# A change to a kernel

A Trainium2 kernel in raw Bass. Each change is traced through the code before it is run; then its result is given, and at the end why.

## The inputs

From the reference program:

~~~python
D_MODEL = 1024
BATCH = 1
SEQ = 256
DEPTH = 4
N_MIXERS = 3
Q_BLOCK = 128
RMS_EPS = 1e-6
SB_HEADS = 16
SB_HEAD_DIM = D_MODEL // SB_HEADS
S5_GROUP = 16
S5_GROUPS = D_MODEL // S5_GROUP
S5_STATE = 64
S5_DT_MIN = 1e-3
S5_DT_MAX = 1e-1
MLA_HEADS = 16
MLA_NOPE = 64
MLA_ROPE = 32
MLA_V = 64
MLA_Q_RANK = 384
MLA_KV_RANK = 256
ROPE_THETA = 10000.0
D_FF = 2816
N_EXPERTS = 8
TOP_K = 2
D_FF_EXPERT = 1408
N_SB = (DEPTH + 2) // 3
N_S5 = (DEPTH + 1) // 3
N_MLA = DEPTH // 3
N_DENSE = (DEPTH + 1) // 2
N_MOE = DEPTH // 2
kernel_name = 'hybrid_stickbreak_s5_mla_moe_trunk'
~~~

The reference program's inputs, by name, type and shape:

~~~text
x: float32 [1, 256, 1024]
norm_mix: float32 [4, 1024]
norm_ffn: float32 [4, 1024]
final_norm: float32 [1024]
sb_w_qkv: float32 [2, 1024, 3072]
sb_w_o: float32 [2, 1024, 1024]
s5_lambda_re: float32 [1, 64, 64]
s5_lambda_im: float32 [1, 64, 64]
s5_log_dt: float32 [1, 64]
s5_b_re: float32 [1, 64, 64, 16]
s5_b_im: float32 [1, 64, 64, 16]
s5_c_re: float32 [1, 64, 16, 64]
s5_c_im: float32 [1, 64, 16, 64]
s5_d: float32 [1, 1024]
s5_w_glu: float32 [1, 1024, 2048]
mla_w_in: float32 [1, 1024, 672]
mla_q_norm: float32 [1, 384]
mla_w_q_b: float32 [1, 384, 1536]
mla_kv_norm: float32 [1, 256]
mla_w_kv_b: float32 [1, 256, 2048]
mla_w_o: float32 [1, 1024, 1024]
ffn_w_gate_up: float32 [2, 1024, 5632]
ffn_w_down: float32 [2, 2816, 1024]
moe_w_router: float32 [2, 1024, 8]
moe_b_router: float32 [2, 8]
moe_w_gate_up: float32 [2, 8, 1024, 2816]
moe_w_down: float32 [2, 8, 1408, 1024]
~~~

## The kernel

This version passes the check below. Parts that the changes do not touch are left out, as marked.

~~~python
from contextlib import ExitStack
import numpy as np
import concourse.bass as bass
from concourse import mybir
F32 = mybir.dt.float32
F32R = mybir.dt.float32r
U32 = mybir.dt.uint32
I32 = mybir.dt.int32
ALU = mybir.AluOpType
ACT = mybir.ActivationFunctionType
AX = mybir.AxisListType
P = 128
D = 1024
L = 256
TT = L // P
KC = D // P
# ... lines 17 to 50 left out
    half = ROPE // 2
# ... lines 52 to 83 left out
def weight_pieces():
    pieces = []
    base = {}
# ... lines 87 to 97 left out
    def mark(name):
        base[name] = len(pieces)
    DCOLS = widths(D)
    def add_sb(a):
        mark(f"sb{a}")
        for i in range(3):
            add_cols("sb_w_qkv", (a,), D, [(i * D + c, w) for c, w in DCOLS])
        add_cols("sb_w_o", (a,), D, DCOLS)
# ... lines 106 to 115 left out
    for c0, cw in DCOLS:
# ... lines 117 to 120 left out
    for half in range(2):
        add_cols("mla_w_q_b", (0,), QR, [(half * 768, 768)])
        add_cols("mla_w_kv_b", (0,), KVR, [(half * 1024, 1024)])
    add_cols("mla_w_o", (0,), D, DCOLS)
# ... lines 125 to 127 left out
    return pieces, base
# ... lines 129 to 138 left out
def hybrid_trunk(nc, consts, gain_cols, w_all, x_in, norm_mix, norm_ffn, final_norm, lam_re_in, lam_im_in,
                 log_dt_in, s5_bc, s5_skip, mla_q_norm, mla_kv_norm, w_router,
                 b_router, moe_w_gate_up, moe_w_down, out):
    pieces, base = weight_pieces()
    DCOLS = widths(D)
# ... lines 144 to 147 left out
    with ExitStack() as ctx:
# ... lines 149 to 151 left out
        def sem(name):
            sems[name] = ctx.enter_context(nc.semaphore(name))
            return sems[name]
        PS = ctx.enter_context(nc.psum_tensor("PS", [P, 8, 512], F32))
# ... lines 156 to 200 left out
                    ("pp", [P, 2, 2, L], F32), ("y1", [P, 2, 512], F32), ("dd", [P, 2, P], F32), ("yt", [P, 2, L], F32),
                    ("sgl", [P, TT, W], F32), ("prod", [P, TT, W], F32),
                    ("pad_s5", [P, 3 * KB], F32),
                    ("decay", [P, 2, 4, L // 4], F32), ("kb", [P, 2, 4, P], F32), ("xx", [P, 2, 2, 4, L // 4], F32))
        s5g = s5m
        mo = stage(H, ("hh", [P, TT, D], F32R), ("hl", [P, TT, D], F32R),
                   ("gt", [P, D], F32), ("msg", [P, W], F32), ("mact", [P, W], F32),
                   ("mhi0", [P, W], F32R), ("mhi1", [P, W], F32R),
                   ("mlo0", [P, W], F32R), ("mlo1", [P, W], F32R),
                   ("pick", [P, TT, P], F32R), ("put", [P, TT, P], F32R),
                   ("yhi", [P, D], F32R), ("ylo", [P, D], F32R),
                   ("wr", [P, KC, NE], F32), ("wrh", [P, KC, NE], F32R), ("wrl", [P, KC, NE], F32R),
                   ("lg", [P, TT, NE], F32), ("top", [P, TT, NE], F32), ("topi", [P, TT, NE], U32),
                   ("topf", [P, TT, NE], F32), ("oh", [P, TT, 2, NE], F32), ("sel", [P, TT, NE], F32),
                   ("gw", [P, TT, 4], F32), ("route", [P, NE, 3, TT], F32), ("rb", [P, NE], F32), ("cmx", [P, 1], F32), ("lgt", [NE, L], F32),
                   ("cur", [P, 2, TT], F32), ("curg", [P, TT], F32), ("ysb", [P, D], F32),
                   ("rk", [P, TT, 2], F32), ("off", [P, TT, 2], F32), ("offi", [P, TT, 2], I32),
                   ("use", [P, TT, 2], F32), ("gy", [P, TT, 2], F32))
        h = mo["h"]
        fetched = stage(("pad_yg", [P, TT, D], F32), ("yg", [P, 2 * TT, D], F32))
        ov = stage(("pad_ov", [P, 8 * KB], F32), ("oT", [P, KC, P], F32), ("owg", [P, KC, P], F32),
                   ("owu", [P, KC, P], F32), ("owd", [P, D], F32), ("osilu", [P, P], F32), ("oact", [P, P], F32),
                   ("oy", [P, D], F32), ("opick", [P, TT, P], F32), ("oput", [P, TT, P], F32))
        ml = stage(("cn", [P, TT, QR + KVR + ROPE], F32), ("pad_ml", [P, 11 * KB - TT * (QR + KVR + ROPE)], F32),
                   ("mg", [P, QR + KVR], F32), ("pad_ml2", [P, 5 * KB - QR - KVR], F32),
                   ("kTm", [QH, HEADS, L], F32), ("vm", [P, TT, D], F32),
                   ("qt", [P, TT, HEADS // 2 * QH], F32), ("rt", [P, 4 * TT * HEADS // 2 * 16], F32),
                   ("pad_ml3", [P, 3 * KB], F32), ("st", [P, 12], F32), ("nm", [P, 4, 2], F32), ("mx", [P, 4, 2], F32),
                   ("sm", [P, HEADS, 2], F32), ("ri", [P, 2, 4], F32))
        mlb = stage(("qTm", [QH, HEADS, L], F32), ("pad_mlb", [P, 24 * KB], F32),
                    ("pb0", [P, 384], F32), ("pb1", [P, 384], F32), ("pb2", [P, 384], F32), ("pb3", [P, 384], F32),
                    ("pt0", [P, 384], F32), ("pt1", [P, 384], F32), ("ot", [P, 2, TT, 256], F32))
        ml.update({k: v for k, v in mlb.items()})
        tabs = nc.dram_tensor("s5_tables", [KC, P, SLOT], F32, kind="Internal").ap()
        y_mem = nc.dram_tensor("expert_rows", [(NE - 1) * P, D], F32, kind="Internal").ap()
        afd = nc.dram_tensor("s5_rows_af", [ST, 8, P], F32, kind="Internal").ap()
        raw_in = [sem(f"raw_in{i}") for i in range(RAW)]
        hi_done = sem("hi_done")
        lo_done = sem("lo_done")
        w_used = sem("w_used")
        x_in_s = [sem(f"x_in{t}") for t in range(TT)]
        cst_in, cst2_in, cols_in = sem("cst_in"), sem("cst2_in"), sem("cols_in")
        gain_in = sem("gain_in")
        x_up, x_most = sem("x_up"), sem("x_most")
        first_hi, first_lo = sem("first_hi"), sem("first_lo")
        rs_diag, rs_bc = sem("rs_diag"), sem("rs_bc")
        chain_v, chain_g = sem("chain_v"), sem("chain_g")
        nrm_sq, nrm_ms, nrm_rs, nrm_h = sem("nrm_sq"), sem("nrm_ms"), sem("nrm_rs"), sem("nrm_h")
        nrm_tp, nrm_hi, nrm_lo = sem("nrm_tp"), sem("nrm_hi"), sem("nrm_lo")
        out_s = sem("out_s")
        CHAIN_V = [0]
        def split3(pe, o, st, mv, start, stop):
            (sh, sl), (mh, mlw) = st, mv
            pe.matmul(o, sh, mlw, start=start, stop=False, skip_group_check=True)
            pe.matmul(o, sl, mh, start=False, stop=False, skip_group_check=True)
            return pe.matmul(o, sh, mh, start=False, stop=stop, skip_group_check=True)
        def wpiece(p, k, w):
            v = [q[p % SPL][:, 0:k * w].rearrange("p (k w) -> p k w", k=k) for q in (whi, wlo)]
            return v[0], v[1]
        def at(pair, *ix):
            return pair[0][ix], pair[1][ix]
        TAB0 = base["s5"] + RAW - 1
        assert KC % RAW == 0
        def table(c):
            return raw[(TAB0 + c) % RAW]
        def table_in(eng, c):
            eng.wait_ge(raw_in[(TAB0 + c) % RAW], 16 * ((TAB0 + c) // RAW + 1))
        def psize(p0):
            return pieces[p0][3] // P * pieces[p0][5]
        def load_piece(sp, p0, de=0):
            if TAB0 <= p0 < base["moe0"]:
                sp.wait_ge(s5_o, p0 + 1 - TAB0 + KC - RAW)
            elif p0 >= RAW:
                sp.wait_ge(lo_done, p0 - RAW + 1 + MOE_PIECES * de)
            n = psize(p0)
            src = w_all[p0] if type(de) is int else \
                w_all[bass.ds(p0 + MOE_PIECES * de, 1)].rearrange("a p n -> (a p) n")
            sp.dma_start(raw[p0 % RAW][:, 0:n], src[:, 0:n]).then_inc(raw_in[p0 % RAW], 16)
        def split_hi(act, p0, de=0):
            if p0 >= NP:
                return
            n = psize(p0)
            act.wait_ge(raw_in[p0 % RAW], 16 * (p0 // RAW + 1 + (KC // RAW if p0 >= TAB0 else 0))
                        + 16 * (MOE_PIECES // RAW) * de)
            if p0 >= SPL:
                act.wait_ge(w_used, p0 - SPL + 1 + MOE_PIECES * de)
            act.activation(whi[p0 % SPL][:, 0:n], raw[p0 % RAW][:, 0:n], ACT.Copy).then_inc(hi_done, 1)
# ... lines 288 to 314 left out
        def sp_program(sp):
# ... lines 316 to 319 left out
            for p0 in range(base["s5"] + RAW - 1):
# ... lines 321 to 323 left out
                if p0 == base["sb0"] + 8 + SPL + RAW:
                    s5_taps_load(sp, 0)
                    s5_powers_load(sp, 0)
                if p0 == base["sb0"] + 9 + SPL + RAW:
                    s5_taps_store(sp, 0)
                    s5_taps_load(sp, 1)
                    s5_powers_store(sp, 0)
                    s5_powers_load(sp, 1)
                for c in range(1, KC):
                    if p0 == base["dense0"] + (ND["d", c - 3] if c >= 3 else ND["g", c - 1]) + SPL + RAW:
                        s5_powers_store(sp, c)
                        if c + 1 < KC:
                            s5_powers_load(sp, c + 1)
                    if p0 == base["dense0"] + ND["u", c - 1] + SPL + RAW:
                        s5_taps_store(sp, c)
                        if c + 1 < KC:
                            s5_taps_load(sp, c + 1)
            s5_loads(sp)
            for p0 in range(base["s5"] + RAW - 1, base["moe0"]):
                load_piece(sp, p0)
            sp.wait_ge(s5_o, KC)
            moe_loads(sp, 0)
            for p0 in range(base["mla"], base["moe1"]):
                load_piece(sp, p0)
            moe_loads(sp, 1)
            for t in range(TT):
                sp.wait_ge(nrm_h, TT * WHOLE[8] + t + 1)
                sp.dma_start(out[0].rearrange("(t p) d -> t p d", p=P)[t], h[:, t, :]).then_inc(out_s, 16)
            sp.wait_ge(out_s, 16 * TT)
        def moe_loads(sp, m):
            b = base[f"moe{m}"]
            with sp.Fori(0, NE) as e:
                for s in range(MOE_PIECES):
                    load_piece(sp, b + s, e)
        def x_ready(eng, n, t):
            if n == 0:
                eng.wait_ge(x_in_s[t], 16)
            else:
                eng.wait_ge(x_up, TT * (n - 1) + t + 1)
        STAGES = ["sb0", "dense0", "s5", "moe0", "mla", "dense1", "sb1", "moe1"]
        def held_back(n, count):
            return range(base[STAGES[n]] + SPL - count, base[STAGES[n]] + SPL) if 1 <= n < 8 else ()
        WHOLE = {2: 0, 3: 1, 7: 2, 8: 3}
        TURNS = [8, 8, 4, 4, 8, 8, 8, 4]
        TP0 = [sum(TURNS[:n]) for n in range(8)]
        LO0 = [TP0[n] - (4 if n > 2 else 0) for n in range(8)]
        MOST = {1: 1, 2: 2, 5: 3, 6: 4, 7: 5}
        AFTER_PROJ = ((6, 0), (7, 0), (2, 0), (3, 0), (6, 1), (7, 1), (4, 0), (5, 0))
        CHUNK_AT = {0: ((0, 0), (1, 0), (2, 0), (3, 0), (7, 0), (4, 0), (5, 0), (6, 0)),
                    1: AFTER_PROJ, 5: AFTER_PROJ,
                    4: ((4, 0), (5, 0), (6, 0), (7, 0), (2, 0), (3, 0), (4, 1), (5, 1)),
                    6: ((0, 0), (1, 0), (2, 0), (3, 0), (0, 1), (1, 1), (2, 1), (3, 1))}
        def chunk(n, k):
            bank, half = CHUNK_AT[n][k]
            return PS[:, bank, half * L:half * L + L]
        def gain_of(n, k):
            return gain_t[:, n * KC + k:n * KC + k + 1]
        def turn_x(pe, n, ks):
            for k in ks:
                bank, half = CHUNK_AT[n][k]
                if half and n in (4, 6):
                    pe.wait_ge(nrm_lo, LO0[n] + CHUNK_AT[n].index((bank, 0)) + 1)
                for t in range(TT):
                    i = pe.transpose(PS[:, bank, half * L + t * P:half * L + (t + 1) * P],
                                     x[:, t, k * P:(k + 1) * P], ident)
                i.then_inc(nrm_tp, 1)
        def rows_sq(act, n):
            for t in range(TT):
                x_ready(act, n, t)
                act.activation(h[:, t, :], x[:, t, :], ACT.Square, accum_out=stat[:, 0, t:t + 1])\
                    .then_inc(nrm_sq, 1)
        def norm_act(act, n):
            if n not in WHOLE:
                if n == 0:
                    act.wait_ge(cols_in, 16)
                for k in range(KC):
                    act.wait_ge(nrm_tp, TP0[n] + k + 1)
                    if k == 0 and n in (1, 5):
                        act.wait_ge(w_used, base[STAGES[n]])
                    if n in (1, 5) and CHUNK_AT[n][k][1]:
                        act.wait_ge(nrm_lo, LO0[n] + k - 4 + 1)
                    act.activation(hT_hi[:, k, :], chunk(n, k), ACT.Copy, scale=gain_of(n, k)).then_inc(nrm_hi, 1)
                if n == 0:
                    split_first_hi(act)
                if n == 6:
                    split_hi(act, base["sb1"] + 1)
                rows_sq(act, n)
                for p0 in held_back(n, 1):
                    split_hi(act, p0)
                return
            rows_sq(act, n)
            for p0 in held_back(n, 2 if n == 2 else 1):
                split_hi(act, p0)
            if n == 8:
                return
            if n in (3, 7):
                act.wait_ge(m_wr, 32 * (n // 4 + 1))
                act.activation(mo["wrh"][:], mo["wr"][:], ACT.Copy).then_inc(m_hi, 1)
            for j in range(4):
                act.wait_ge(nrm_tp, TP0[n] + j + 1)
                if n == 2:
                    act.activation(s5m["hTf"][:, 2 * j:2 * j + 2, :].rearrange("p k l -> p (k l)"), PS[:, j, :],
                                   ACT.Copy).then_inc(nrm_hi, 1)
                else:
                    act.activation(hT_hi[:, 2 * j:2 * j + 2, :].rearrange("p k l -> p (k l)"), PS[:, j, :],
                                   ACT.Copy).then_inc(nrm_hi, 1)
        def mean_sq(dve, n):
            for t in range(TT):
                dve.wait_ge(nrm_sq, TT * n + t + 1)
                dve.tensor_scalar(stat[:, 1, t:t + 1], stat[:, 0, t:t + 1], 1.0 / D, EPS, ALU.mult, ALU.add)\
                    .then_inc(nrm_ms, 1)
        def norm_dve(dve, n):
            if n not in WHOLE:
                for k in range(KC):
                    dve.wait_ge(nrm_hi, TP0[n] + k + 1)
                    dve.scalar_tensor_tensor(out=hT_lo[:, k, :], in0=chunk(n, k), scalar=gain_of(n, k),
                                             in1=hT_hi[:, k, :].bitcast(F32), op0=ALU.mult, op1=ALU.subtract)\
                        .then_inc(nrm_lo, 1)
                if n == 0:
                    split_first_lo(dve)
                mean_sq(dve, n)
                if n in (0, 6):
                    for t in range(TT):
                        dve.wait_ge(nrm_rs, TT * n + t + 1)
                        dve.tensor_scalar(RS_DIAG[:, t, :], ident, stat[:, 2, t:t + 1], None, ALU.mult)\
# ... lines 449 to 453 left out
            for t in range(TT):
                dve.wait_ge(nrm_rs, TT * n + t + 1)
                if t == 0:
                    dve.wait_ge(gain_in, 16 * (WHOLE[n] + 1))
# ... lines 458 to 463 left out
            for j in range(4 if n not in (2, 8) else 0):
                dve.wait_ge(nrm_hi, TP0[n] + j + 1)
                v = slice(2 * j, 2 * j + 2)
                dve.tensor_tensor(hT_lo[:, v, :].rearrange("p k l -> p (k l)"), PS[:, j, :],
                                  hT_hi[:, v, :].rearrange("p k l -> p (k l)").bitcast(F32), ALU.subtract)\
                    .then_inc(nrm_lo, 1)
# ... lines 470 to 472 left out
        def norm_pool(pool, n):
# ... lines 474 to 479 left out
            if n in (2, 7):
                pool.wait_ge(nrm_h, TT * (WHOLE[n] + 1))
                pool.dma_start(gain[:], gain_src(n + 1)).then_inc(gain_in, 16)
        def gain_after_sb(pool, a, n):
            pool.wait_ge(at_q, PAIRS * (a + 1))
            pool.wait_ge(at_k, PAIRS * (a + 1))
            pool.dma_start(gain[:], gain_src(n)).then_inc(gain_in, 16)
        def keep_warm(pe, bank, count):
            for _ in range(count):
                pe.matmul(PS[:, bank, :], ident, cst[:, C_IOTA:C_IOTA + 512], start=True, stop=True,
                          skip_group_check=True)
        WARM_BANK = (None, 7, 0, 4, 0, 7, 0, 7, None)
        def norm_pe(pe, n):
            if n == 0:
                pe.wait_ge(cst_in, 16)
                for t in range(TT):
                    pe.wait_ge(x_in_s[t], 16)
                    for k in range(KC):
                        bank = CHUNK_AT[0][k][0]
                        i = pe.transpose(PS[:, bank, t * P:(t + 1) * P], x[:, t, k * P:(k + 1) * P], ident)
                        if t == TT - 1:
                            i.then_inc(nrm_tp, 1)
                return
            if n == 4:
                keep_warm(pe, WARM_BANK[n], 4)
                for t in range(TT):
                    x_ready(pe, n, t)
                turn_x(pe, n, range(KC))
                return
            if n == 3:
                pe.wait_ge(s5_pr, 2)
            keep_warm(pe, WARM_BANK[n], 4)
            for t in range(TT):
                pe.wait_ge(nrm_h, TT * WHOLE[n] + t + 1)
                for k in range(KC):
                    o = (k % 2) * L + t * P
                    i = pe.transpose(PS[:, k // 2, o:o + P], h[:, t, k * P:(k + 1) * P], ident)
                    if t == TT - 1 and k % 2:
                        i.then_inc(nrm_tp, 1)
            keep_warm(pe, 7, 2)
        def hT_ready(pe, n, k=KC - 1):
            pe.wait_ge(nrm_lo, LO0[n] + (k // 2 if n in WHOLE else k) + 1)
# ... lines 522 to 528 stand in the diff
                piece_ready(pe, p)
                wp = wpiece(p, KC, w)
                for t in range(TT):
                    for k in range(KC):
                        if i == 0 and t == 0:
# ... lines 534 to 542 stand in the diff
                dve.wait_ge(w_used, b0 + i + 1)
                for t in range(TT):
                    ins = dve.tensor_tensor(x[:, t, c0:c0 + w], x[:, t, c0:c0 + w], PS[:, 2 * i + t, 0:w], ALU.add)
                    if i == len(DCOLS) - 1:
                        ins.then_inc(x_up, 1)
                    elif i == len(DCOLS) - 2 and t == TT - 1:
                        ins.then_inc(x_most, 1)
                if i < len(DCOLS) - 2:
                    split_lo(dve, b0 + i + SPL)
                    if between:
                        between()
        def proj_act(act, b0):
            for i in range(len(DCOLS) - 1):
                split_hi(act, b0 + i + SPL)
        at_q, at_k, at_va, at_vd = sem("at_q"), sem("at_k"), sem("at_va"), sem("at_vd")
        at_z, at_self, at_l, at_sp, at_m = (sem("at_z"), sem("at_self"), sem("at_l"),
                                                sem("at_sp"), sem("at_m"))
        at_c, at_w, at_wm, at_pv, at_oh, at_ol = (sem("at_c"), sem("at_w"), sem("at_wm"), sem("at_pv"),
                                                  sem("at_oh"), sem("at_ol"))
        NB = D // P
        QT, KT, VV = att["qT"], att["kT"], att["vv"]
        AZ, SP_, PW = [att["az0"], att["az1"]], [att["sp0"], att["sp1"]], [att["pw0"], att["pw1"]]
        QKB = ((4, 5, 6), (7, 2, 3))
        QKW = [w // P for _, w in DCOLS]
        def qk_bank(n, c):
            return PS[:, QKB[n % 2][c], 0:L]
        def zpair(i):
            return PS[:, 2 * (i % 3):2 * (i % 3) + 2, 0:384]
        RS_DIAG, RS_ROW = att["az0"][:, :, 0:P], gain[:, 0:L]
        def first_columns(pe, p, norm):
            wp = wpiece(p, KC, W)
            def part(c, ks):
                for k in ks:
                    last = split3(pe, qk_bank(0, c), at(wp, slice(None), k, slice(c * P, (c + 1) * P)),
                                  at((hT_hi, hT_lo), slice(None), k, slice(None)), k == 0, k == KC - 1)
                return last
            if norm == 0:
                hT_ready(pe, norm)
                pe.wait_ge(first_lo, 1)
                for c in range(QKW[0]):
                    part(c, range(4))
                piece_ready(pe, p)
            else:
                piece_ready(pe, p)
                hT_ready(pe, norm, 3)
                part(0, range(4))
                x_ready(pe, norm, 0)
                part(1, range(4))
                late_turns(pe, norm)
                part(2, range(4))
            for c in range(QKW[0]):
                for k in range(4, KC):
                    if c == 0:
                        hT_ready(pe, norm, k)
                    last = part(c, (k,))
            last.then_inc(w_used, 1)
            if norm == 0:
                pe.wait_ge(cst2_in, 16)
            for t in range(TT):
                pe.wait_ge(rs_diag, 2 * (norm // 6) + t + 1)
                last = pe.matmul(PS[:, 0, t * P:(t + 1) * P], ones, RS_DIAG[:, t, :], start=(t == 0), stop=(t == TT - 1),
                                 skip_group_check=True)
            last.then_inc(rs_bc, 1)
        def sb_pe(pe, a, n):
            b0 = base[f"sb{a}"]
            norm = n
            for s in range(2):
                for i, (c0, w) in enumerate(DCOLS):
                    p = b0 + 3 * s + i
                    wp = wpiece(p, KC, w)
                    n = 3 * s + i
                    if n == 0:
                        first_columns(pe, p, norm)
                        continue
                    piece_ready(pe, p)
                    if n in (2, 3, 4):
                        pe.wait_ge(at_q, NB * a + sum(QKW[:n - 1]))
                    elif n == 5:
                        pe.wait_ge(at_k, NB * a + QKW[0])
                    for c in range(w // P):
                        for k in range(KC):
                            last = split3(pe, qk_bank(n, c), at(wp, slice(None), k, slice(c * P, (c + 1) * P)),
                                          at((hT_hi, hT_lo), slice(None), k, slice(None)), k == 0, k == KC - 1)
                    last.then_inc(w_used, 1)
            for i, (c0, w) in enumerate(DCOLS):
                p = b0 + 6 + i
                piece_ready(pe, p)
                wp = wpiece(p, KC, w)
                if i == 1:
                    pe.wait_ge(at_k, NB * (a + 1))
                if i == 2:
                    pe.wait_ge(at_va, 3 * a + 1)
                    pe.wait_ge(at_vd, 3 * a + 1)
                for t in range(TT):
# ... lines 637 to 640 left out
                last.then_inc(w_used, 1)
# ... lines 642 to 693 left out
            proj_pe(pe, b0 + 9, lambda k: pe.wait_ge(at_ol, PAIRS * a + k + 1), norm + 1)
        def sb_act(act, a, n):
            b0 = base[f"sb{a}"]
            for i, (c0, w) in enumerate(DCOLS):
# ... lines 698 to 701 left out
            for i, (c0, w) in enumerate(DCOLS):
                act.wait_ge(w_used, b0 + 6 + i + 1)
# ... lines 704 to 729 left out
        def sb_dve(dve, a, n):
            b0 = base[f"sb{a}"]
            def link(ins):
                CHAIN_V[0] += 1
                ins.then_inc(chain_v, 1)
# ... lines 735 to 737 left out
            for i, (c0, w) in enumerate(DCOLS):
                dve.wait_ge(w_used, b0 + i + 1)
# ... lines 740 to 744 left out
            for i, (c0, w) in enumerate(DCOLS):
                dve.wait_ge(w_used, b0 + 3 + i + 1)
# ... lines 747 to 750 left out
            for i, (c0, w) in enumerate(DCOLS):
                dve.wait_ge(w_used, b0 + 6 + i + 1)
# ... lines 753 to 764 left out
                    dve.wait_ge(at_oh, PAIRS * a + k + 1)
                    dve.tensor_tensor(hT_lo[:, k, :], PS[:, 6 + k % 2, 0:L], hT_hi[:, k, :].bitcast(F32),
                                      ALU.subtract).then_inc(at_ol, 1)
                if a == 0 and i >= 2:
                    s5_turns_dve(dve, i - 2)
            if a == 0:
                s5_taps_dve(dve, 0)
                proj_dve(dve, b0 + 9, lambda: s5_powers_dve(dve, 0))
            else:
                proj_dve(dve, b0 + 9)
        def sb_pool(pool, a, n):
            def strict(t):
                for j in range(2):
                    v = t[:, j, :].rearrange("p (c q) -> p c q", q=P)[:, 0:3:2, :]
                    last = pool.affine_select(out=v, in_=v, compare_op=ALU.is_gt, fill=0.0, base=0,
                                              pattern=[[0, 2], [1, P]], channel_multiplier=-1)
                return last
            for i in range(PAIRS + 1):
                if i < PAIRS:
                    pool.wait_ge(at_sp, PAIRS * a + i + 1)
                    strict(SP_[i % 2]).then_inc(at_m, 1)
                if i >= 1:
                    pool.wait_ge(at_w, PAIRS * a + i)
                    strict(PW[(i - 1) % 2]).then_inc(at_wm, 1)
        f_silu, f_mul, f_tp, f_hi, f_lo = sem("f_silu"), sem("f_mul"), sem("f_tp"), sem("f_hi"), sem("f_lo")
        f_down = sem("f_down")
        JD = len(GU_D)
        AHI, ALO = [ff["ahi0"], ff["ahi1"]], [ff["alo0"], ff["alo1"]]
        def numbered(n):
            return {key: s for s, key in enumerate(ffn_order(n))}
        ND, NX = numbered(JD), numbered(len(GU_E))
        def turn_at(j):
            return (4 if j == 1 else 2) * 512
        def dense_pe(pe, f, n):
            b0 = base[f"dense{f}"]
            def gate_or_up(kind, j):
                p, w = b0 + ND[kind, j], GU_D[j][1]
                piece_ready(pe, p)
                wp = wpiece(p, KC, w)
                bank = 0 if kind == "g" else 2
                by_chunk = kind == "g" and j == 0
# ... lines 806 to 812 stand in the diff
                                  at((hT_hi, hT_lo), slice(None), k, slice(t * P, (t + 1) * P)),
                                  at(wp, slice(None), k, slice(None)), k == 0, k == KC - 1)
                last.then_inc(w_used, 1)
            def last_downs():
                for half in range(2):
                    for t in range(TT):
                        for i in (JD - 2, JD - 1):
                            p, kc = b0 + ND["d", i], GU_D[i][1] // P
                            if half == 0 and t == 0:
                                piece_ready(pe, p)
                                pe.wait_ge(f_lo, JD * f + i + 1)
                            wp = wpiece(p, kc, D)
                            for c in range(kc):
                                s = slice(c * L + t * P, c * L + (t + 1) * P)
                                last = split3(pe, PS[:, 4 + 2 * t + half, :], (AHI[i % 2][:, s], ALO[i % 2][:, s]),
                                              at(wp, slice(None), c, slice(half * 512, half * 512 + 512)),
                                              False, i == JD - 1 and c == kc - 1)
                            if half == 1 and t == TT - 1:
# ... lines 831 to 839 stand in the diff
                        pe.wait_ge(f_silu, JD * f + j)
                    gate_or_up("g", j)
                if 1 <= j <= JD:
                    pe.wait_ge(f_mul, JD * f + j)
                    for c in range(GU_D[j - 1][1] // P):
                        for t in range(TT):
                            o = turn_at(j) + c * L + t * P
                            last = pe.transpose(psf[:, o:o + P], ff["act"][:, t, c * P:(c + 1) * P], ident)
                    last.then_inc(f_tp, 1)
                if j == JD + 1:
                    last_downs()
                elif 2 <= j < JD:
                    i = j - 2
                    p, kc = b0 + ND["d", i], GU_D[i][1] // P
                    piece_ready(pe, p)
                    pe.wait_ge(f_lo, JD * f + i + 1)
                    wp = wpiece(p, kc, D)
                    for t in range(TT):
                        for half in range(2):
                            for c in range(kc):
                                s = slice(c * L + t * P, c * L + (t + 1) * P)
                                last = split3(pe, PS[:, 4 + 2 * t + half, :], (AHI[i % 2][:, s], ALO[i % 2][:, s]),
                                              at(wp, slice(None), c, slice(half * 512, half * 512 + 512)),
                                              i == 0 and c == 0, False)
                    last.then_inc(w_used, 1)
                if j < JD:
                    if j >= 2:
                        pe.wait_ge(f_lo, JD * f + j)
                    gate_or_up("u", j)
        def dense_act(act, f, n):
            b0 = base[f"dense{f}"]
            for j in range(JD + 2):
                if j < JD:
                    p, w = b0 + ND["g", j], GU_D[j][1]
                    act.wait_ge(w_used, p + 1)
                    if j >= 1:
                        act.wait_ge(f_mul, JD * f + j)
                    else:
                        act.wait_ge(nrm_rs, TT * (n + 1))
                    for t in range(TT):
                        i = act.activation(ff["sg"][:, t, 0:w], PS[:, t, 0:w], ACT.Silu, scale=stat[:, 2, t:t + 1])
# ... lines 881 to 885 left out
                    act.activation(AHI[(j - 1) % 2][:, 0:m], psf[:, turn_at(j):turn_at(j) + m], ACT.Copy)\
                        .then_inc(f_hi, 1)
                if 2 <= j < JD:
                    split_hi(act, b0 + ND["d", j - 2] + SPL)
                if j < JD:
                    split_hi(act, b0 + ND["u", j] + SPL)
        def dense_dve(dve, f, n):
            b0 = base[f"dense{f}"]
            for j in range(JD + 2):
                if 1 <= j <= JD:
                    m = GU_D[j - 1][1] // P * L
                    if j < JD:
                        split_lo(dve, b0 + ND["g", j] + SPL)
                    dve.wait_ge(f_hi, JD * f + j)
                    dve.tensor_tensor(ALO[(j - 1) % 2][:, 0:m], psf[:, turn_at(j):turn_at(j) + m],
                                      AHI[(j - 1) % 2][:, 0:m].bitcast(F32), ALU.subtract).then_inc(f_lo, 1)
                elif j == 0:
                    split_lo(dve, b0 + ND["g", j] + SPL)
                if 2 <= j < JD:
                    split_lo(dve, b0 + ND["d", j - 2] + SPL)
                if j < JD:
                    if f == 0 and j + 1 < KC:
                        s5_powers_dve(dve, j + 1)
                    p, w = b0 + ND["u", j], GU_D[j][1]
                    dve.wait_ge(w_used, p + 1)
                    dve.wait_ge(f_silu, JD * f + j + 1)
                    for t in range(TT):
                        i = dve.scalar_tensor_tensor(out=ff["act"][:, t, 0:w], in0=PS[:, 2 + t, 0:w],
                                                     scalar=stat[:, 2, t:t + 1], in1=ff["sg"][:, t, 0:w],
                                                     op0=ALU.mult, op1=ALU.mult)
                    i.then_inc(f_mul, 1)
                    split_lo(dve, p + SPL)
                    if f == 0 and j + 1 < KC:
                        s5_taps_dve(dve, j + 1)
            for half in range(2):
                c = slice(half * 512, half * 512 + 512)
                for t in range(TT):
                    if (half, t) == (1, TT - 1):
                        dve.wait_ge(w_used, b0 + 3 * JD)
                    else:
                        dve.wait_ge(f_down, 3 * f + 2 * half + t + 1)
                    i = dve.tensor_tensor(x[:, t, c], x[:, t, c], PS[:, 4 + 2 * t + half, :], ALU.add)
                    if half == 1:
                        i.then_inc(x_up, 1)
                    elif t == TT - 1:
                        i.then_inc(x_most, 1)
        s5_ld, s5_a, s5_g, s5_rows, s5_parT, s5_parE = (sem("s5_ld"), sem("s5_a"), sem("s5_g"), sem("s5_rows"),
                                                        sem("s5_parT"), sem("s5_parE"))
        s5_rd, s5_af, s5_bs = sem("s5_rd"), sem("s5_af"), [sem("s5_bs0"), sem("s5_bs1")]
        s5_pa, s5_gp, s5_gd, s5_dec = sem("s5_pa"), sem("s5_gp"), sem("s5_gd"), sem("s5_dec")
        s5_gw, s5_ww, s5_cn = sem("s5_gw"), sem("s5_ww"), sem("s5_cn")
        s5_tw = [sem("s5_tw0"), sem("s5_tw1")]
        s5_in, s5_m, s5_x, s5_o, s5_y1, s5_k, s5_ke, s5_dd = (
            sem("s5_in"), sem("s5_m"), sem("s5_x"), sem("s5_o"), sem("s5_y1"), sem("s5_k"), sem("s5_ke"), sem("s5_dd"))
        s5_cv, s5_ac, s5_ge, s5_yh, s5_yl, s5_sg, s5_pr = (
            sem("s5_cv"), sem("s5_ac"), sem("s5_ge"), sem("s5_yh"), sem("s5_yl"), sem("s5_sg"), sem("s5_pr"))
        T_G, T_W, T_B, T_R = slice(0, 1280), slice(1280, 2304), slice(2304, 2560), slice(2560, 3072)
        def tab_g(c):
            return table(c)[:, T_G].rearrange("p (r q i o) -> p r q i o", r=4, q=2, i=5)
        def tab_b(c):
            return table(c)[:, T_B].rearrange("p (r q o) -> p r q o", r=4, q=2)
        def tab_w(c):
            return table(c)[:, T_W].rearrange("p (n q s) -> p n q s", n=4, q=2)
        def tab_r(c):
            return table(c)[:, T_R].rearrange("p (a l) -> p a l", a=2)
        R = setup["r_w"]
        r_dtb = setup["r_dt"][:].rearrange("t (g a) -> t g a", a=1).to_broadcast([ST, 2, SS])
        def row(i):
            return R[:, i, :]
        def row2(i):
            return R[:, i, :].rearrange("t (g p) -> t g p", g=2)
        LRDT, ANG, KK, RED, TMP, ABS, A_RE, A_IM, DEN, MAG, CO, SI, F_RE, F_IM = range(14)
        RG = [0]
        def glink(pool, ins):
            RG[0] += 1
            ins.then_inc(chain_g, 1)
            pool.wait_ge(chain_g, RG[0])
        def s5_setup_pool(pool):
            pool.dma_start(setup["r_lr"][:], lam_re_in[0].rearrange("(t g) p -> t (g p)", g=2)).then_inc(s5_ld, 16)
            pool.dma_start(setup["r_li"][:], lam_im_in[0].rearrange("(t g) p -> t (g p)", g=2)).then_inc(s5_ld, 16)
            pool.dma_start(setup["r_ldt"][:], log_dt_in[0].rearrange("(t g) -> t g", g=2)).then_inc(s5_ld, 16)
        def s5_setup_pool2(pool):
            lr, li = setup["r_lr"], setup["r_li"]
            g2 = lambda t: t[:].rearrange("t (g p) -> t g p", g=2)
            pool.wait_ge(cst_in, 16)
            pool.wait_ge(s5_a, 1)
            glink(pool, pool.tensor_tensor(row2(LRDT), g2(lr), r_dtb, ALU.mult))
            glink(pool, pool.tensor_tensor(row2(ANG), g2(li), r_dtb, ALU.mult))
            magic = float(1.5 * 2 ** 23)
            glink(pool, pool.tensor_scalar(row(TMP), row(ANG), 1.0 / TWO_PI, None, ALU.mult))
# ... lines 976 to 1033 left out
        def s5_turns_dve(dve, part):
# ... lines 1035 to 1039 left out
            def link(ins):
                k[0] += 1
                ins.then_inc(chain_v, 1)
# ... lines 1043 to 1051 left out
            if part == 0:
# ... lines 1053 to 1064 left out
            elif part == 1:
# ... lines 1066 to 1069 left out
            else:
                c_, s_ = (ff["ta_c"], ff["ta_s"]) if part < 5 else (ff["tb_c"], ff["tb_s"])
                n = 2 ** ((part - 2) % 3)
# ... lines 1073 to 1084 left out
                if part < 7:
# ... lines 1086 to 1146 left out
        def s5_powers_dve(dve, c):
            k = [CHAIN_V[0]]
            def link(ins):
                k[0] += 1
                ins.then_inc(chain_v, 1)
# ... lines 1152 to 1173 left out
        def s5_taps_dve(dve, c):
            k = [CHAIN_V[0]]
            def link(ins):
                k[0] += 1
                ins.then_inc(chain_v, 1)
# ... lines 1179 to 1194 left out
        def s5_pe(pe):
# ... lines 1196 to 1260 left out
            b0 = base["s5"]
            for i, (c0, w) in enumerate(DCOLS):
                for q in range(2):
# ... lines 1264 to 1275 left out
                    last.then_inc(w_used, 1)
        def s5_act(act):
# ... lines 1278 to 1307 left out
            b0 = base["s5"]
            for i, (c0, w) in enumerate(DCOLS):
                split_hi(act, b0 + 2 * i + SPL)
                act.wait_ge(w_used, b0 + 2 * i + 2)
# ... lines 1312 to 1315 left out
                if i < len(DCOLS) - 1:
                    split_hi(act, b0 + 2 * i + 1 + SPL)
        def s5_dve(dve):
            vk = [CHAIN_V[0]]
            def mark(ins):
                vk[0] += 1
                ins.then_inc(chain_v, 1)
# ... lines 1323 to 1361 left out
            def link(ins):
                dve.wait_ge(chain_v, mark(ins))
            b0 = base["s5"]
            for i, (c0, w) in enumerate(DCOLS):
                if i < len(DCOLS) - 1:
# ... lines 1367 to 1372 left out
                for t in range(TT):
                    ins = dve.tensor_tensor(x[:, t, c0:c0 + w], x[:, t, c0:c0 + w], s5g["prod"][:, t, 0:w], ALU.add)
                    if i == len(DCOLS) - 1:
                        ins.then_inc(x_up, 1)
                if i < len(DCOLS) - 1:
                    link(ins)
# ... lines 1379 to 1403 left out
        def s5_loads(sp):
            for c in range(KC):
# ... lines 1406 to 1408 left out
                if c < RAW:
                    sp.wait_ge(lo_done, base["s5"] + c)
# ... lines 1411 to 1443 left out
        def moe_split(m, e, s):
            b = base[f"moe{m}"]
            return (b + MOE_PIECES * e + s, 0) if type(e) is int else (b + s, e)
        def moe_pe(pe, m, n):
# ... lines 1448 to 1496 left out
            def expert(e, first, last_e, par):
                g = NE * m + e
                def gate_or_up(kind, j):
# ... lines 1500 to 1507 left out
                    last.then_inc(w_used, 1)
# ... lines 1509 to 1515 left out
                def down(j, between=None):
# ... lines 1517 to 1536 left out
                    last.then_inc(w_used, 1)
# ... lines 1538 to 1567 left out
        def moe_act(act, m, n):
# ... lines 1569 to 1581 left out
            def expert(e, first, last_e, par):
# ... lines 1583 to 1586 left out
                def used(kind, j):
                    p, de = moe_split(m, e, NX[kind, j])
                    act.wait_ge(w_used, p + 1 + MOE_PIECES * de)
# ... lines 1590 to 1636 left out
        def moe_dve(dve, m, n):
            mk = [CHAIN_V[0]]
            def link(ins):
                mk[0] += 1
                ins.then_inc(chain_v, 1)
# ... lines 1642 to 1730 left out
            def expert(e, first, last_e, par):
# ... lines 1732 to 1740 left out
                for j in range(JE):
# ... lines 1742 to 1748 left out
                    dve.wait_ge(w_used, p + 1 + MOE_PIECES * de)
# ... lines 1750 to 1792 left out
            for t in range(TT):
                dve.sem_inc(x_up, 1)
        def moe_pool(pool, m, n):
            for t in range(TT):
                x_ready(pool, n, t)
# ... lines 1798 to 1928 left out
        def mla_pool(pool):
            for t in range(TT):
                x_ready(pool, 4, t)
# ... lines 1932 to 1939 left out
        def mla_pe(pe):
            b0 = base["mla"]
            for q, w in enumerate((QR, KVR + ROPE)):
# ... lines 1943 to 1951 left out
                last.then_inc(w_used, 1)
# ... lines 1953 to 1962 left out
            for i in range(2):
# ... lines 1964 to 1978 left out
                last.then_inc(w_used, 1)
# ... lines 1980 to 2001 left out
                last.then_inc(w_used, 1)
# ... lines 2003 to 2062 left out
        def mla_act(act):
            b0 = base["mla"]
            act.wait_ge(nrm_sq, TT * 5)
            for q, w in enumerate((QR, KVR)):
                act.wait_ge(w_used, b0 + q + 1)
# ... lines 2068 to 2077 left out
            for i in range(2):
                act.wait_ge(w_used, b0 + 3 + 2 * i)
# ... lines 2080 to 2088 left out
                act.wait_ge(w_used, b0 + 4 + 2 * i)
# ... lines 2090 to 2095 left out
            for i in range(HEADS + 5):
                if i < HEADS:
# ... lines 2098 to 2101 left out
                    for t, (c, w) in enumerate(((0, P), (P, L))):
                        ins = act.activation(pb[:, c:c + w], PS[:, i % 3, c:c + w], ACT.Exp,
                                             bias=ml["nm"][:, i % 4, t:t + 1], scale=MLA_SCALE,
                                             accum_out=ml["sm"][:, i, t:t + 1])
                    ins.then_inc(l_p, 1)
# ... lines 2107 to 2113 left out
        def mla_dve(dve):
            b0 = base["mla"]
            st = ml["st"]
            k = [CHAIN_V[0]]
            def link(ins):
                k[0] += 1
                ins.then_inc(chain_v, 1)
# ... lines 2121 to 2162 left out
            for i in range(2):
                dve.wait_ge(w_used, b0 + 3 + 2 * i)
# ... lines 2165 to 2179 left out
                dve.wait_ge(w_used, b0 + 4 + 2 * i)
# ... lines 2181 to 2333 left out
~~~

## The check

Each version is built for the chip and then run in the instruction-level simulator with its race detector on. The run must end, and the outputs must be finite and agree with the reference within bounds. A version can fail by a data race, a semaphore race, a deadlock, NaN or inf, wrong values, a read of memory that it has not written, or a refusal by the build. The simulator fills memory that was never written with NaN and refuses most reads of bytes that still belong to an earlier tile.

## Change 1, to the kernel above

~~~diff
--- before.py
+++ after.py
@@ -522,7 +522,7 @@
         def late_turns(pe, n):
             for t in range(TT):
                 x_ready(pe, n, t)
-            turn_x(pe, n, range(4, KC) if n == 6 else range(6, KC))
+            turn_x(pe, n, range(KC))
         def proj_pe(pe, b0, ready, n):
             for i, (c0, w) in enumerate(DCOLS):
                 p = b0 + i
@@ -534,9 +534,6 @@
                             ready(k)
                         last = split3(pe, PS[:, 2 * i + t, 0:w], at((hT_hi, hT_lo), slice(None), k, slice(t * P, (t + 1) * P)),
                                       at(wp, slice(None), k, slice(None)), k == 0, k == KC - 1)
-                    if i == len(DCOLS) - 1 and t == 0 and n not in WHOLE:
-                        pe.wait_ge(x_most, MOST[n])
-                        turn_x(pe, n, range(6))
                 last.then_inc(w_used, 1)
         def proj_dve(dve, b0, between=None):
             for i, (c0, w) in enumerate(DCOLS):
@@ -806,7 +803,7 @@
                 for t, k in [(t, k) for k in range(KC) for t in range(TT)] if by_chunk else \
                         [(t, k) for t in range(TT) for k in range(KC)]:
                     if by_chunk and t == 0:
-                        if k == 2:
+                        if k == 0:
                             late_turns(pe, n)
                         hT_ready(pe, n, k)
                     last = split3(pe, PS[:, bank + t, 0:w],
@@ -831,9 +828,6 @@
                                 last.then_inc(w_used, 1)
                         if (half, t) != (1, TT - 1):
                             last.then_inc(f_down, 1)
-                        if (half, t) == (1, 0) and n + 1 == 6:
-                            pe.wait_ge(x_most, MOST[6])
-                            turn_x(pe, 6, range(4))
             for j in range(JD + 2):
                 if j < JD:
                     if j >= 1:
~~~

### Trace

1. The diff, hunk by hunk.
 - `late_turns`: `turn_x` over `range(KC)` for each n, where it was chunks 6-7, or 4-7 for n=6. It touches the PS banks of `CHUNK_AT[n]` and increments `nrm_tp`.
 - `proj_pe`: drops `pe.wait_ge(x_most, MOST[n])` and `turn_x(pe, n, range(6))`, which stood before the last `w_used` increment.
 - `gate_or_up` in `dense_pe`: `late_turns` moves from k == 2 to k == 0.
 - `last_downs`: drops the `x_most` wait and `turn_x(pe, 6, range(4))`.

2. Counts. Does `nrm_tp` still reach its targets? For n=1, `TP0[1]` is 8, and one `late_turns` gives eight increments, 9 to 16. `CHUNK_AT` order is k order, as before. For n=6, `TURNS[6]` is 8 and eight come from `late_turns`. No chunk is turned twice or omitted. `x_most` keeps its increments but loses these waiters, which blocks nobody.

3. Is x complete when n=1 turns it? `late_turns` calls `x_ready(pe, 1, t)`, so `x_up` reaches 1 and then 2. Those increments come from the last column group's adds, on the in-order VectorE queue after the other groups' adds. This is stronger than the removed `x_most` wait, and banks 2-5 have been read out by those adds. That suspicion closes.

4. Dense order at n=1: at k == 0, t == 0, `late_turns` precedes `hT_ready(pe, n, 0)`, so PE does not wait for its own later turn. Gate uses banks 0 and 1, which `AFTER_PROJ` does not name. No hang arises here.

5. Bank sharing at n=1. `AFTER_PROJ` puts chunk 0 at (6,0), chunk 1 at (7,0), chunk 4 at (6,1) and chunk 5 at (7,1). Chunks 0 and 4 therefore share bank 6 on all partitions. What keeps the write of chunk 4 away from the reads of chunk 0?
 - In `turn_x`, the guard is `if half and n in (4, 6)`, so PE does not wait for n=1.
 - In `norm_act`, at k == 0, `act.wait_ge(w_used, base[STAGES[n]])` holds ScalarE until all projection pieces are used. Earlier, `turn_x(range(6))` preceded the last of those increments on PE, and the Trainium skill's TensorE page says matmuls complete in program order. That wait therefore covered chunks 4 and 5 too.
 - After the change, the increment fires before `dense_pe` and before any turn. The wait is met early and covers no transpose.

6. First trips by hand: PE finishes chunk 0 and raises `nrm_tp` to 9. ScalarE, waiting for `TP0[1] + 0 + 1` = 9, may read bank 6, columns 0-255. PE goes on through chunks 1, 2 and 3 and writes chunk 4 into bank 6, columns 256-511, with no wait. VectorE also reads chunk 0 in bank 6, after `nrm_hi` 9. Nothing makes PE wait for either read, and neither read waits for `nrm_tp` 13. Chunks 1 and 5 in bank 7 repeat it. ScalarE's `nrm_lo` wait for k=4 orders ScalarE against VectorE, not PE against either. The bytes are disjoint, but the skill's PSUM page says a TensorE write against another engine's access to one bank and quadrant collides even at disjoint columns. The accesses are unordered.

7. The last trips, chunks 6 and 7, use banks 4 and 5, each alone. They were already late turns and do not add a pair. n=5 has the same `CHUNK_AT` as n=1 and repeats the pair after the MLA projection.

8. n=6, in `first_columns`, non-zero branch: `piece_ready(pe, p)`, then `hT_ready(pe, norm, 3)`, which waits for `nrm_lo >= LO0[6] + 4`. VectorE raises that after `nrm_hi`, which ScalarE raises after `nrm_tp >= TP0[6] + 4`. The only turns for n=6 now stand in `late_turns(pe, norm)`, after `part(0, ...)`, `x_ready` and `part(1, ...)` on the same PE queue. The removed `turn_x(pe, 6, range(4))` was what supplied chunks 0-3. PE waits on its own later instruction, so no order escapes a stop here.

9. Weighing: two faults. The stop at n=6 is certain but lies at the seventh stage. The unordered bank 6 access appears in the second stage, on the first dense block, and the absence of ordering does not depend on the schedule. Actual overlap in time is less sure, since three chunk turns stand between chunk 0 and chunk 4. A detector that judges by ordering at bank level should meet the PSUM conflict first; one that judges by bytes or by overlap in time would leave the deadlock. The forecast is a data race at n=1, with the hang as the rival.

Verdict before the run: it fails with a data race (chance of passing: 2 in 100).

### Result

The version failed with a data race.

~~~text
PsumBankConflict: PSUM bank conflict (core 0): Activation READ(PS) and the earlier PE WRITE(PS) both use PSUM bank 6, partitions 0-31, and nothing orders them: the earlier instruction is PE instruction #819 and engine Activation is only synchronized with PE instructions through #811.
Prior Instruction I-6286 :  PE Matmult out=[dt.float32@PS_set+3456:[[4096, 128], [1, 128]]] in=[dt.float32@cst_set:[[1092, 128], [1, 128]], dt.float32@x_set+1536:[[2048, 128], [1, 128]]] start_tensor_calc=True stop_tensor_calc=True is_transpose=True tile_size=(128, 128) tile_position=(0, 0)  update:S[nrm_tp]++1
Current Instruction I-762 : ACT Activation wait:S[w_used]>=12 out=[dt.float32r@hT_hi_set:[[2048, 128], [1, 256]]] in=[dt.float32@PS_set+3072:[[4096, 128], [1, 256]], 0, dt.float32@gain_t_set+8:[[64, 128], [1, 1]], 0] func=ActivationFunctionType.Copy  update:S[nrm_hi]++1
~~~

## Trying a fix

Step 6 found the race: Matmult #819 writes chunk 4 at PS+3456; Activation reads chunk 0 at PS+3072, ordered only through #811. Guarding every second half in `turn_x` orders it; n=5 matches. Step 8's stop at n=6 needs `late_turns` before `hT_ready`.

~~~diff
--- before.py
+++ after.py
@@ -382,5 +382,5 @@
             for k in ks:
                 bank, half = CHUNK_AT[n][k]
-                if half and n in (4, 6):
+                if half:
                     pe.wait_ge(nrm_lo, LO0[n] + CHUNK_AT[n].index((bank, 0)) + 1)
                 for t in range(TT):
@@ -582,9 +582,8 @@
             else:
                 piece_ready(pe, p)
+                late_turns(pe, norm)
                 hT_ready(pe, norm, 3)
                 part(0, range(4))
-                x_ready(pe, norm, 0)
                 part(1, range(4))
-                late_turns(pe, norm)
                 part(2, range(4))
             for c in range(QKW[0]):
~~~

PE now writes chunk 4 only after `nrm_lo` shows that VectorE, and ScalarE before it, finished chunk 0. Chunks 0-3 need nothing from later PE work, so the guard can be met. At n=6 all eight turns precede the `nrm_lo` wait, and both x rows are complete before banks 4-6 are written. The main risk is `piece_ready`, still ahead of the turns, or a left-out dependence on the old early turns; it looks small. Chance of passing: 90 in 100.

The patched version passed the check.

The run confirms that bank 6 is ordered at n=1 and that the patched version does not stop at n=6; the patched version was not run on a chip. The patch cures both faults. Neither hunk was tested alone. At n=6 `part(0, ...)` and `part(1, ...)` no longer stand ahead of the late turns, so PE waits for both x rows before either. The `piece_ready` risk in the forecast rested on left-out lines and did not come about.

## Why change 1 failed

The deciding rule is in the message: one PSUM bank, the same partitions, and nothing that orders two engines. The Trainium skill's PSUM page agrees, disjoint columns included. Before the change, ScalarE's `w_used` wait covered `turn_x(pe, n, range(6))`, which stood ahead of that increment.

The second fault has its own rule: an in-order queue must not wait for a count that only its own later instructions can bring about.

On a chip, overlap in time would raise `PSUM_COLLISION` and can corrupt the read; that was not run.

The trace in hindsight. The forecast was right. Steps 5 and 6 decided it: they named the bank, the read, the write and the emptied `w_used` wait. The result settles step 9's doubt: the checker judged by bank and by order. Step 8's stop at n=6 was a second fault that follows from printed code; it was never seen in a run, because the simulator stopped first.

To carry over. When PE writes are moved past a semaphore increment, check which waits on that increment had covered them, and whether two halves of one PSUM bank still have an order between the reads of the first and the write of the second. Check also that no wait on PE now stands ahead of the PE writes that it depends on.
